# A change to a kernel

A Trainium2 kernel in Tile. Each change is traced through the code before it is run; then its result is given, and at the end why.

## The inputs

From the reference program:

~~~python
D_MODEL = 2048
BATCH = 1
SEQ = 256
DEPTH = 2
HEAD_DIM = 64
N_HEADS_A = D_MODEL // HEAD_DIM
N_KV_A = N_HEADS_A // 8
GROUP_A = N_HEADS_A // N_KV_A
N_HEADS_B = D_MODEL // HEAD_DIM
WINDOW = 128
BLOCK = 128
D_FF = 4 * D_MODEL
N_MIXERS = 2
N_A_LAYERS = (DEPTH + 1) // 2
N_B_LAYERS = DEPTH // 2
RMS_EPS = 1e-5
kernel_name = "hybrid_swa_sink_alibi_stickbreaking_sqrelu"
_drawn_inputs = setup_inputs
def setup_inputs(seed: int = 0) -> dict:
    key = jax.random.key(seed)
    ks = jax.random.split(key, 12)
    d = D_MODEL
    qkv_a = (N_HEADS_A + 2 * N_KV_A) * HEAD_DIM
    qkv_b = 3 * N_HEADS_B * HEAD_DIM
    x = jax.random.normal(ks[0], (BATCH, SEQ, d), jnp.float32)
    a_w_qkv = jax.random.normal(ks[1], (N_A_LAYERS, d, qkv_a), jnp.float32) * d ** -0.5
    a_w_o = jax.random.normal(ks[2], (N_A_LAYERS, N_HEADS_A * HEAD_DIM, d), jnp.float32) * (N_HEADS_A * HEAD_DIM) ** -0.5
    a_sinks = jax.random.normal(ks[3], (N_A_LAYERS, N_HEADS_A), jnp.float32) * 0.5
    b_w_qkv = jax.random.normal(ks[4], (N_B_LAYERS, d, qkv_b), jnp.float32) * d ** -0.5
    b_w_o = jax.random.normal(ks[5], (N_B_LAYERS, N_HEADS_B * HEAD_DIM, d), jnp.float32) * (N_HEADS_B * HEAD_DIM) ** -0.5
    norm_mix = 1.0 + 0.02 * jax.random.normal(ks[6], (DEPTH, d), jnp.float32)
    norm_mlp = 1.0 + 0.02 * jax.random.normal(ks[7], (DEPTH, d), jnp.float32)
    mlp_w_in = jax.random.normal(ks[8], (DEPTH, d, D_FF), jnp.float32) * d ** -0.5
    mlp_w_out = jax.random.normal(ks[9], (DEPTH, D_FF, d), jnp.float32) * D_FF ** -0.5
    final_norm = 1.0 + 0.02 * jax.random.normal(ks[10], (d,), jnp.float32)
    return {"x": x, "a_w_qkv": a_w_qkv, "a_w_o": a_w_o, "a_sinks": a_sinks,
            "b_w_qkv": b_w_qkv, "b_w_o": b_w_o, "norm_mix": norm_mix,
            "norm_mlp": norm_mlp, "mlp_w_in": mlp_w_in, "mlp_w_out": mlp_w_out,
            "final_norm": final_norm}
def setup_inputs(seed=0):
    import zlib
    import numpy as np
    out = dict(_drawn_inputs(seed))
    spreads = {}
    factors = {'norm_mix': 3.948, 'final_norm': 8.187, 'a_sinks': 5.729, 'norm_mlp': 3.301}
    for name, (base, spread) in spreads.items():
        noise = np.random.default_rng([zlib.crc32(name.encode()), seed]).standard_normal(out[name].shape)
        drawn = base * np.exp(spread * noise) if base else spread * noise
        out[name] = __import__('jax').numpy.asarray(drawn.astype(out[name].dtype))
    for name, factor in factors.items():
        out[name] = (out[name] * factor).astype(out[name].dtype)
    return out
~~~

## The kernel

This version passes the check below. Lines that stand in the diff are not repeated here, as marked.

~~~python
# ... lines 1 to 4 stand in the diff
from concourse import mybir
from concourse.masks import make_identity
from concourse._compat import with_exitstack
F32 = mybir.dt.float32
F32R = mybir.dt.float32r
# ... lines 10 to 15 stand in the diff
HD = 64
NH = 32
NKV = 4
DFF = 8192
NDT = D // P
KC = 8
WC = 256
# ... lines 23 to 45 stand in the diff
    src = w[k0 * P : (k0 + KC) * P, c0 : c0 + WC].rearrange("(t p) c -> p t c", p=P)
    return [(lambda raw: raw, src)]
def query_pairs(w, k0, c0, c1):
    loads = []
    for u in range(2):
        for part, c in enumerate((c0, c1)):
            src = w[k0 * P : (k0 + KC) * P, c + u * HD : c + (u + 1) * HD].rearrange("(t p) c -> p t c", p=P)
            o = (2 * u + part) * HD
            loads.append((lambda raw, o=o: raw[:, :, o : o + HD], src))
    return loads
def paired_rows(w, gp, c0):
    loads = []
    for par in range(2):
        r0 = gp * 1024 + par * 512
        src = w[r0 : r0 + 512, c0 : c0 + WC].rearrange("(t d) c -> d t c", d=HD)
        loads.append((lambda raw, par=par: raw[par * HD : (par + 1) * HD], src))
    return loads
@with_exitstack
def trunk_kernel(ctx: ExitStack, tc, x, a_w_qkv, a_w_o, a_sinks, b_w_qkv, b_w_o, norm_mix, norm_mlp,
                 mlp_w_in, mlp_w_out, final_norm, out):
# ... lines 66 to 100 stand in the diff
    make_identity(nc, ident)
    ones = const.tile([P, P], F32, name="ones")
    nc.vector.memset(ones, 1.0)
# ... lines 104 to 115 stand in the diff
        else:
            sq = stat.tile([P, S], F32, name="sq", tag="ta", bufs=3)
            nc.scalar.activation(out=sq, in_=src, func=AF.Square)
            nc.vector.tensor_add(out=acc, in0=acc, in1=sq)
    def rsqrt(sums, n, name):
        v = stat.tile([P, n], F32, name=f"v{n}", tag="tb", bufs=3)
        nc.vector.tensor_scalar(out=v, in0=sums, scalar1=1.0 / D, scalar2=EPS, op0=ALU.mult, op1=ALU.add)
        s = stat.tile([P, n], F32, name=f"s{n}", tag="tb", bufs=3)
        nc.scalar.sqrt(s, v)
        nc.vector.reciprocal(out=s, in_=s)
        a = stat.tile([P, n], F32, name=f"a{n}", tag="tb", bufs=3)
        nc.vector.tensor_mul(out=a, in0=s, in1=s)
        nc.vector.tensor_mul(out=a, in0=a, in1=v)
        nc.vector.tensor_scalar(out=a, in0=a, scalar1=-0.5, scalar2=1.5, op0=ALU.mult, op1=ALU.add)
        r = stat.tile([P, n], F32, name=name, bufs=2)
        nc.vector.tensor_mul(out=r, in0=s, in1=a)
        return r
    def row_scale(acc):
        b = bank("pt", 1)
        nc.tensor.matmul(b[:, :S], lhsT=ones, rhs=acc, start=True, stop=True)
        return rsqrt(b[:, :S], S, "rbc")
    def col_scale(acc):
        b = bank("pt", 1)
        for tt in range(2):
# ... lines 140 to 174 stand in the diff
        nc.scalar.copy(out=low, in_=b[:, S:])
        t = stat.tile([P, S], F32, name=name, tag="tb", bufs=3)
        nc.vector.tensor_add(out=t, in0=b[:, :S], in1=low)
        return t
    def split(hi, lo, src):
        nc.scalar.copy(out=hi, in_=src)
        nc.vector.tensor_tensor(out=lo, in0=src, in1=hi.bitcast(F32), op=ALU.subtract)
    def scaled(tmp, b, r, name):
        t = summed(tmp, b)
        f = tmp.tile([P, S], F32, name=f"{name}f", bufs=2)
        nc.vector.tensor_mul(out=f, in0=t, in1=r)
        hl = tmp.tile([P, 2, S], F32R, name=f"{name}hl", bufs=2)
        split(hl[:, 0, :], hl[:, 1, :], f)
        return f, hl
    def residual(tmp, b, dt):
        t = stat.tile([P, S], F32, name="res", tag="ta", bufs=3)
        nc.vector.tensor_add(out=t, in0=b[:, :S], in1=xT[:, dt, :])
# ... lines 192 to 217 stand in the diff
        for hh in range(2):
            p = pT[hh]
            nc.tensor.matmul(o, lhsT=vh(hh, 0), rhs=p[:, :, 0:S], start=(hh == 0), stop=False)
            nc.tensor.matmul(ov[:, :, P:], lhsT=vh(hh, 1), rhs=p[:, :, S:], start=False, stop=False)
            nc.tensor.matmul(o[:, :S], lhsT=vl(hh, 0), rhs=p[:, 0, 0:S], start=False, stop=False)
            nc.tensor.matmul(o[:, P:S], lhsT=vl(hh, 1), rhs=p[:, 0, S:], start=False, stop=(hh == 1))
        t = summed(tmp, o)
        split(attnT[:, i, 0, :], attnT[:, i, 1, :], t)
    def head_scores(hh, qf, q, kf, k):
        rows = slice(hh * HD, (hh + 1) * HD)
        b = bank("s", 2)
        nc.tensor.matmul(b[:, :S], lhsT=q[rows, 0, P:], rhs=k[rows, 0, :], start=True, stop=False)
        nc.tensor.matmul(b[:, :S], lhsT=q[rows, 1, P:], rhs=k[rows, 0, :], start=False, stop=False)
        nc.tensor.matmul(b[:, :S], lhsT=q[rows, 0, P:], rhs=k[rows, 1, :], start=False, stop=True)
        nc.tensor.matmul(b[:, S : S + P], lhsT=qf[rows, :P], rhs=kf[rows, :P], start=True, stop=True)
        return b
    def transposed(tmp, p):
        b = bank("pt", 1)
        for n, src in enumerate((p[:, S : S + P], p[:, 0:P], p[:, P:S])):
            nc.tensor.transpose(b[:, n * P : (n + 1) * P], src, ident)
        pT = tmp.tile([P, 2, 3 * P], F32R, name="pT", bufs=3)
        split(pT[:, 0, :], pT[:, 1, :], b[:, : 3 * P])
# ... lines 240 to 256 stand in the diff
        nc.gpsimd.iota(dist[:, :S], pattern=[[-1, S]], base=P, channel_multiplier=1,
                       allow_small_or_imprecise_dtypes=True)
        nc.gpsimd.affine_select(out=dist[:, :S], in_=dist[:, :S], pattern=[[-1, S]], compare_op=ALU.is_ge,
                                fill=BIG, base=P, channel_multiplier=1)
        nc.gpsimd.affine_select(out=dist[:, :S], in_=dist[:, :S], pattern=[[1, S]], compare_op=ALU.is_gt,
                                fill=BIG, base=0, channel_multiplier=-1)
        nc.gpsimd.tensor_copy(out=dist[:, S:], in_=dist[:, P:S])
# ... lines 264 to 275 stand in the diff
            vf = stat.tile([P, 2, 2, HD], F32, name="vf", tag="tb", bufs=3)
# ... lines 277 to 331 stand in the diff
                if hf == 1:
                    acc = new_acc()
                for j in range(8):
                    banks = proj(32, h)
                    for u in range(2):
                        dt = 2 * j + u
# ... lines 338 to 360 stand in the diff
                                fill=-BIG, base=0, channel_multiplier=1)
        attnT = tmp.tile([P, NDT, 2, S], F32R, name="attnT")
        vpads = [tmp.tile([P, 2, 2, 2, 3, HD], F32R, name=f"vpad{n}") for n in range(2)]
        rests = [tmp.tile([P, S + P + 2], F32, name=f"rest{n}") for n in range(2)]
# ... lines 365 to 373 stand in the diff
                nc.vector.scalar_tensor_tensor(out=vf.rearrange("p g u d -> p (g u d)"), in0=b[:, :S],
                                               scalar=rc[:, 2 * tt : 2 * tt + 1], in1=low, op0=ALU.mult, op1=ALU.add)
# ... lines 376 to 401 stand in the diff
    for c in range(2):
        tiles = slice(c * NDT // 2, (c + 1) * NDT // 2)
        for tt in range(2):
            y = xT[:, tiles, tt * P : (tt + 1) * P]
            if tt:
                nc.scalar.activation(out=y, in_=y, func=AF.Copy, scale=rc[:, 2 * tt : 2 * tt + 1])
            else:
                nc.vector.tensor_scalar_mul(out=y, in0=y, scalar1=rc[:, 2 * tt : 2 * tt + 1])
            nc.sync.dma_start(out=out[tt * P : (tt + 1) * P].rearrange("t (d p) -> t d p", p=P)[:, tiles], in_=y)
_INS = ["x", "a_w_qkv", "a_w_o", "a_sinks", "b_w_qkv", "b_w_o", "norm_mix", "norm_mlp", "mlp_w_in", "mlp_w_out",
        "final_norm"]
_OUTS = [((1, S, D), "float32")]
def kernel(**inputs):
    import numpy as _np
    import concourse.bacc as _bacc
    import concourse.tile as _tile
    from concourse import mybir as _mybir
    from concourse.bass_utils import run_bass_kernel_spmd as _run
    nc = _bacc.Bacc("TRN2", target_bir_lowering=False, num_devices=1)
    arrays, args = {}, []
    for name in _INS:
        a = _np.ascontiguousarray(inputs[name])
        arrays[f"in_{name}_dram"] = a
        args.append(nc.dram_tensor(f"in_{name}_dram", a.shape, _mybir.dt.from_np(a.dtype), kind="ExternalInput").ap())
    for i, (shape, dtype) in enumerate(_OUTS):
        dt = _mybir.dt.from_np(_np.dtype(dtype))
        args.append(nc.dram_tensor(f"out_{i}_dram", shape, dt, kind="ExternalOutput").ap())
    with _tile.TileContext(nc) as tc:
        trunk_kernel(tc, *args)
    r = _run(nc, [arrays], core_ids=[0])
    got = tuple(r.results[0][f"out_{i}_dram"] for i in range(len(_OUTS)))
    return got[0]
~~~

## The check

Each version is built for the chip and then run in the instruction-level simulator with its race detector on. The run must end, and the outputs must be finite and agree with the reference within bounds. A version can fail by a data race, a semaphore race, a deadlock, NaN or inf, wrong values, a read of memory that it has not written, or a refusal by the build. The simulator fills memory that was never written with NaN and refuses most reads of bytes that still belong to an earlier tile. Tile gives a tile its slot at its first write; tiles of one tag take their slots in the order in which the code first writes them, while other ready work may be reordered; a deadlock over slots is found when the kernel is built.

## Change 1, to the kernel above

~~~diff
--- before.py
+++ after.py
@@ -1,4 +1,5 @@
 import math
+from collections import deque
 from contextlib import ExitStack
 import concourse.bass as bass
 import concourse.tile as tile
@@ -10,6 +11,7 @@
 AF = mybir.ActivationFunctionType
 ALU = mybir.AluOpType
 AX = mybir.AxisListType
+ET = mybir.EngineType
 P = 128
 S = 256
 D = 2048
@@ -23,23 +25,28 @@
 HALF = DFF // 2
 EPS = 1e-5
 BIG = 1e30
-PREFETCH = 2
+AHEAD = 2
+RAWS = 3
 class WeightStream:
     def __init__(self, nc, pool, specs):
         self.nc, self.pool, self.specs = nc, pool, specs
-        self.tiles, self.used = [], 0
-    def _emit(self, loads):
-        nc = self.nc
-        raw = self.pool.tile([P, KC, WC], F32, name="wraw", bufs=3)
-        for place, src in loads:
-            nc.sync.dma_start(out=place(raw), in_=src)
-        wt = self.pool.tile([P, 2, KC, WC], F32R, name="wsplit", bufs=PREFETCH + 1)
+        self.raws, self.tiles, self.used, self.ahead = [], [], 0, 0
+    def load(self):
+        if len(self.raws) < len(self.specs):
+            raw = self.pool.tile([P, KC, WC], F32, name="wraw", bufs=RAWS)
+            for place, src in self.specs[len(self.raws)]:
+                self.nc.sync.dma_start(out=place(raw), in_=src)
+            self.raws.append(raw)
+    def split(self):
+        nc, raw = self.nc, self.raws[len(self.tiles)]
+        wt = self.pool.tile([P, 2, KC, WC], F32R, name="wsplit", bufs=AHEAD + 1)
         nc.scalar.copy(out=wt[:, 0], in_=raw)
         nc.vector.tensor_tensor(out=wt[:, 1], in0=raw, in1=wt[:, 0].bitcast(F32), op=ALU.subtract)
         self.tiles.append(wt)
+        self.load()
     def next(self):
-        while len(self.tiles) < min(self.used + PREFETCH + 1, len(self.specs)):
-            self._emit(self.specs[len(self.tiles)])
+        while len(self.tiles) < min(self.used + self.ahead + 1, len(self.specs)):
+            self.split()
         self.used += 1
         return self.tiles[self.used - 1]
 def plain(w, k0, c0):
@@ -66,35 +73,50 @@
     nc = tc.nc
     x, out = x[0], out[0]
     wqa, woa, wqb, wob = a_w_qkv[0], a_w_o[0], b_w_qkv[0], b_w_o[0]
+    halves = (0, KC)
+    def columns(w):
+        cs = range(0, D, WC)
+        return [(k, c) for k in halves for c in cs[:2]] + [(k, c) for c in cs[2:] for k in halves]
     specs = []
-    for c0 in (D, D + 256):
-        specs += [plain(wqa, k, c0) for k in (0, KC)]
+    for c0 in (D, D + WC):
+        specs += [plain(wqa, k, c0) for k in halves]
     for gp in range(2):
         for i in range(0, 8, 2):
             c0 = gp * 1024 + i * HD
-            specs += [query_pairs(wqa, k, c0, c0 + 512) for k in (0, KC)]
-    for c0 in range(0, D, WC):
-        specs += [paired_rows(woa, gp, c0) for gp in range(2)]
+            specs += [query_pairs(wqa, k, c0, c0 + 512) for k in halves]
+    specs += [paired_rows(woa, k // KC, c0) for k, c0 in columns(woa)]
     def mlp_specs(l):
         r = []
         for hf in range(2):
             for c0 in range(hf * HALF, (hf + 1) * HALF, WC):
-                r += [plain(mlp_w_in[l], k, c0) for k in (0, KC)]
+                r += [plain(mlp_w_in[l], k, c0) for k in halves]
             for c0 in range(0, D, WC):
                 r += [plain(mlp_w_out[l], hf * 32 + k, c0) for k in range(0, 32, KC)]
         return r
     specs += mlp_specs(0)
     for c0 in range(0, D, WC):
         for base in (2 * D, D, 0):
-            specs += [plain(wqb, k, base + c0) for k in (0, KC)]
-    for c0 in range(0, D, WC):
-        specs += [plain(wob, k, c0) for k in (0, KC)]
+            specs += [plain(wqb, k, base + c0) for k in halves]
+    specs += [plain(wob, k, c0) for k, c0 in columns(wob)]
     specs += mlp_specs(1)
     const = ctx.enter_context(tc.tile_pool(name="const", bufs=1))
     stat = ctx.enter_context(tc.tile_pool(name="stat", bufs=1))
     wpool = ctx.enter_context(tc.tile_pool(name="wpool", bufs=3))
     psum = ctx.enter_context(tc.tile_pool(name="psum", bufs=1, space=bass.MemoryType.PSUM))
+    ctx.enter_context(tc.manual_schedule(engines={ET.PE, ET.Activation, ET.DVE}))
     W = WeightStream(nc, wpool, specs)
+    side = deque()
+    def between():
+        if side:
+            for stage in side.popleft():
+                stage()
+    def at(*stages):
+        for n, stage in stages:
+            side.append([stage])
+            side.extend([] for _ in range(n))
+    def drain():
+        while side:
+            between()
     def bank(tag, bufs):
         return psum.tile([P, 512], F32, name=tag, bufs=bufs)
     ident = const.tile([P, P], F32, name="ident")
@@ -104,12 +126,13 @@
     xT = const.tile([P, NDT, S], F32, name="xT")
     xg = const.tile([P, NDT, 2, S], F32R, name="xg")
     gains = const.tile([P, 5, NDT], F32, name="gains")
-    def prep(dt, layer_gain, src, acc):
+    def prep(dt, layer_gain, src, acc=None):
         g = gains[:, layer_gain, dt : dt + 1]
         nc.scalar.activation(out=xg[:, dt, 0, :], in_=src, func=AF.Copy, scale=g)
         nc.vector.scalar_tensor_tensor(out=xg[:, dt, 1, :], in0=src, scalar=g, in1=xg[:, dt, 0, :].bitcast(F32),
                                        op0=ALU.mult, op1=ALU.subtract)
-        squares(dt, src, acc)
+        if acc is not None:
+            squares(dt, src, acc)
     def squares(dt, src, acc):
         if dt == 0:
             nc.scalar.activation(out=acc, in_=src, func=AF.Square)
@@ -140,35 +163,41 @@
             nc.tensor.matmul(b[:, 2 * tt : 2 * tt + 2], lhsT=acc[:, tt * P : (tt + 1) * P], rhs=ones[:, :2],
                              start=(tt == 0), stop=(tt == 1))
         return rsqrt(b[:, :4], 4, "rcol")
+    def two_banks():
+        return [bank("m", 4) for _ in range(2)]
+    def chunk(banks, c, nk, act):
+        wt = W.next()
+        for t in range(KC):
+            kt = c * KC + t
+            last = kt == nk - 1
+            for j in range(2):
+                wh, wl = [wt[:, u, t, j * P : (j + 1) * P] for u in range(2)]
+                ops = [(banks[j], wh, act[:, kt, :, :]), (banks[j][:, :S], wl, act[:, kt, 0, :])]
+                if last:
+                    ops.reverse()
+                for n, (o, w, a) in enumerate(ops):
+                    nc.tensor.matmul(o, lhsT=w, rhs=a, start=(kt == 0 and n == 0), stop=(last and n == 1))
+            between()
     def proj(nk, act):
-        banks = [bank("m", 4) for _ in range(2)]
+        banks = two_banks()
         for c in range(nk // KC):
-            wt = W.next()
-            for t in range(KC):
-                kt = c * KC + t
-                for j in range(2):
-                    wh, wl = [wt[:, u, t, j * P : (j + 1) * P] for u in range(2)]
-                    last = kt == nk - 1
-                    ops = [(banks[j], wh, act[:, kt, :, :]), (banks[j][:, :S], wl, act[:, kt, 0, :])]
-                    if last:
-                        ops.reverse()
-                    for n, (o, w, a) in enumerate(ops):
-                        nc.tensor.matmul(o, lhsT=w, rhs=a, start=(kt == 0 and n == 0), stop=(last and n == 1))
+            chunk(banks, c, nk, act)
         return banks
     def proj_v(act):
-        banks = [bank("m", 4) for _ in range(2)]
+        banks = two_banks()
         for c in range(NDT // KC):
             wt = W.next()
             for t in range(KC):
                 kt = c * KC + t
+                last = kt == NDT - 1
                 for tt in range(2):
                     ah, al = [act[:, kt, u, tt * P : (tt + 1) * P] for u in range(2)]
-                    last = kt == NDT - 1
                     ops = [(banks[tt], ah, wt[:, :, t, :]), (banks[tt][:, :S], al, wt[:, 0, t, :])]
                     if last:
                         ops.reverse()
                     for n, (o, a, w) in enumerate(ops):
                         nc.tensor.matmul(o, lhsT=a, rhs=w, start=(kt == 0 and n == 0), stop=(last and n == 1))
+                between()
         return banks
     def summed(tmp, b, name="t"):
         low = stat.tile([P, S], F32, name="low", tag="ta", bufs=3)
@@ -192,26 +221,54 @@
         nc.vector.tensor_add(out=xT[:, dt, :], in0=b[:, S:], in1=t)
     def new_acc():
         return stat.tile([P, S], F32, name="acc", bufs=2)
+    scale = {}
     with tc.tile_pool(name="start", bufs=1) as start:
         grow = start.tile([5 * NDT, P], F32, name="grow")
         nc.scalar.dma_start(out=grow[0 : 2 * NDT], in_=norm_mix.rearrange("l (t p) -> (l t) p", p=P))
         nc.scalar.dma_start(out=grow[2 * NDT : 4 * NDT], in_=norm_mlp.rearrange("l (t p) -> (l t) p", p=P))
         nc.scalar.dma_start(out=grow[4 * NDT : 5 * NDT], in_=final_norm.rearrange("(t p) -> t p", p=P))
         xin = [start.tile([P, D], F32, name=f"xin{tt}") for tt in range(2)]
-        for c in range(4):
+        for hf in range(2):
+            cols = slice(hf * D // 2, (hf + 1) * D // 2)
             for tt in range(2):
-                nc.sync.dma_start(out=xin[tt][:, c * 512 : (c + 1) * 512],
-                                  in_=x[tt * P : (tt + 1) * P, c * 512 : (c + 1) * 512])
+                nc.sync.dma_start(out=xin[tt][:, cols], in_=x[tt * P : (tt + 1) * P, cols])
+            W.load()
+        for _ in range(RAWS - 2):
+            W.load()
         gb = bank("pt", 1)
         nc.tensor.transpose(gb[:, : 5 * NDT], grow, ident[: 5 * NDT, : 5 * NDT])
         nc.vector.tensor_copy(out=gains.rearrange("p l t -> p (l t)"), in_=gb[:, : 5 * NDT])
-        acc = new_acc()
-        for dt in range(NDT):
+        def turn(dt):
             b = bank("s", 2)
             for tt in range(2):
                 nc.tensor.transpose(b[:, tt * P : (tt + 1) * P], xin[tt][:, dt * P : (dt + 1) * P], ident)
-            nc.vector.tensor_copy(out=xT[:, dt, :], in_=b[:, :S])
-            prep(dt, 0, xT[:, dt, :], acc)
+            prep(dt, 0, b[:, :S])
+            if dt % 2:
+                nc.scalar.copy(out=xT[:, dt, :], in_=b[:, :S])
+            else:
+                nc.vector.tensor_copy(out=xT[:, dt, :], in_=b[:, :S])
+        sums = stat.tile([P, 4], F32, name="sums")
+        nc.gpsimd.memset(sums, 1.0)
+        def scales():
+            junk = start.tile([P, D], F32, name="junk")
+            for tt in range(2):
+                nc.scalar.activation(out=junk, in_=xin[tt], func=AF.Square, accum_out=sums[:, 2 * tt : 2 * tt + 1])
+            scale["col"] = rsqrt(sums, 4, "rcol")
+            b = bank("pt", 1)
+            for tt in range(2):
+                diag = start.tile([P, P], F32, name="diag", bufs=2)
+                nc.vector.tensor_scalar_mul(out=diag, in0=ident, scalar1=scale["col"][:, 2 * tt : 2 * tt + 1])
+                nc.tensor.matmul(b[:, tt * P : (tt + 1) * P], lhsT=ones, rhs=diag, start=(tt == 0), stop=(tt == 1))
+            scale["row"] = stat.tile([P, S], F32, name="rbc", bufs=2)
+            nc.scalar.copy(out=scale["row"], in_=b[:, :S])
+        for dt in range(KC):
+            turn(dt)
+        W.split()
+        for dt in range(KC, NDT):
+            side.append([lambda dt=dt: turn(dt)])
+        at((1, scales), (0, W.split))
+        keys = proj(NDT, xg)
+        W.ahead = AHEAD
     def heads_out(tmp, pT, vh, vl, attnT, i):
         o = bank("o", 1)
         ov = o.rearrange("p (u q) -> p u q", u=2)
@@ -240,17 +297,34 @@
         return pT
     def out_proj(tmp, attnT, gain):
         acc = new_acc()
-        for j in range(8):
-            banks = proj(NDT, attnT)
+        def ended(j, banks):
             for u in range(2):
                 residual(tmp, banks[u], 2 * j + u)
                 prep(2 * j + u, gain, xT[:, 2 * j + u, :], acc)
+        first = [two_banks(), two_banks()]
+        for c in range(2):
+            for j in range(2):
+                chunk(first[j], c, NDT, attnT)
+                if c:
+                    ended(j, first[j])
+        drain()
+        for j in range(2, 8):
+            ended(j, proj(NDT, attnT))
         return acc
+    def rescale(acc, col=False):
+        def row():
+            scale["row"] = row_scale(acc)
+        def column():
+            scale["col"] = col_scale(acc)
+        side.extend([] for _ in range(5))
+        at((0, row))
+        if col:
+            at((0, column))
+    def query_scale():
+        r8 = stat.tile([P, S], F32, name="r8")
+        nc.vector.tensor_scalar_mul(out=r8, in0=scale["row"], scalar1=1.0 / math.sqrt(HD))
+        return r8
     with tc.tile_pool(name="attn_a", bufs=1) as tmp:
-        r = row_scale(acc)
-        rc = col_scale(acc)
-        r8 = stat.tile([P, S], F32, name="r8")
-        nc.vector.tensor_scalar_mul(out=r8, in0=r, scalar1=1.0 / math.sqrt(HD))
         sinks = tmp.tile([P, NH], F32, name="sinks")
         nc.scalar.dma_start(out=sinks, in_=a_sinks.to_broadcast([P, NH]))
         dist = tmp.tile([P, 3 * P], F32, name="dist")
@@ -264,12 +338,14 @@
         attnT = tmp.tile([P, NDT, 2, S], F32R, name="attnT")
         kf = tmp.tile([P, 2, S], F32, name="kfa")
         k = tmp.tile([P, 2, 2, S], F32R, name="ka")
-        for gp, b in enumerate(proj(NDT, xg)):
+        r, rc = scale["row"], scale["col"]
+        for gp, b in enumerate(keys):
             t = summed(tmp, b)
             nc.vector.tensor_mul(out=kf[:, gp, :], in0=t, in1=r)
             split(k[:, gp, 0, :], k[:, gp, 1, :], kf[:, gp, :])
+        r8 = query_scale()
         vpad = tmp.tile([P, 2, 2, 2, 3, HD], F32R, name="vpad")
-        nc.vector.memset(vpad.bitcast(F32), 0.0)
+        nc.gpsimd.memset(vpad.bitcast(F32), 0.0)
         for tt, b in enumerate(proj_v(xg)):
             low = stat.tile([P, S], F32, name="low", tag="ta", bufs=3)
             nc.scalar.activation(out=low, in_=b[:, S:], func=AF.Copy, scale=rc[:, 2 * tt : 2 * tt + 1])
@@ -277,55 +353,65 @@
             nc.vector.scalar_tensor_tensor(out=vf.rearrange("p g u d -> p (g u d)"), in0=b[:, :S],
                                            scalar=rc[:, 2 * tt : 2 * tt + 1], in1=low, op0=ALU.mult, op1=ALU.add)
             split(vpad[:, 0, tt, :, 0::2, :], vpad[:, 1, tt, :, 0::2, :], vf)
+        def head_pair(gp, i, qf, q):
+            heads = (gp * 16 + i, gp * 16 + 8 + i)
+            st = {}
+            blocks = (slice(0, S), slice(S, S + P))
+            def scores():
+                sc = st["sc"] = tmp.tile([P, 2, 3 * P], F32, name="sc", bufs=2)
+                for hh in range(2):
+                    b = head_scores(hh, qf, q, kf[:, gp, :], k[:, gp])
+                    nc.vector.scalar_tensor_tensor(out=sc[:, hh, :], in0=dist,
+                                                   scalar=-(2.0 ** (-8.0 * (heads[hh] + 1) / NH)),
+                                                   in1=b[:, : 3 * P], op0=ALU.mult, op1=ALU.add)
+                mx = tmp.tile([P, 2, 3], F32, name="mx", bufs=2)
+                nc.vector.tensor_reduce(out=mx, in_=sc.rearrange("p h (b k) -> p h b k", k=P), axis=AX.X, op=ALU.max)
+                nc.vector.tensor_max(out=mx[:, :, 1], in0=mx[:, :, 0], in1=mx[:, :, 1])
+                nm = tmp.tile([P, 2, 2], F32, name="nm", bufs=2)
+                es = st["es"] = tmp.tile([P, 2, 2], F32, name="es", bufs=2)
+                den = st["den"] = tmp.tile([P, 2, 2], F32, name="den", bufs=2)
+                for hh in range(2):
+                    snk = sinks[:, heads[hh] : heads[hh] + 1]
+                    nc.vector.tensor_scalar(out=nm[:, hh, :], in0=mx[:, hh, 1:3], scalar1=snk, scalar2=-1.0,
+                                            op0=ALU.max, op1=ALU.mult)
+                    nc.scalar.activation(out=es[:, hh, :], in_=nm[:, hh, :], func=AF.Exp, bias=snk, scale=1.0)
+                    for blk, cols in enumerate(blocks):
+                        nc.scalar.activation(out=sc[:, hh, cols], in_=sc[:, hh, cols], func=AF.Exp,
+                                             bias=nm[:, hh, blk : blk + 1], scale=1.0,
+                                             accum_out=den[:, hh, blk : blk + 1])
+            def normalise():
+                sc, den = st["sc"], st["den"]
+                nc.vector.tensor_add(out=den, in0=den, in1=st["es"])
+                nc.vector.reciprocal(out=den, in_=den)
+                for hh in range(2):
+                    for blk, cols in enumerate(blocks):
+                        nc.vector.tensor_scalar_mul(out=sc[:, hh, cols], in0=sc[:, hh, cols],
+                                                    scalar1=den[:, hh, blk : blk + 1])
+            def turned(hh):
+                st[hh] = transposed(tmp, st["sc"][:, hh, :])
+            def values():
+                def vpart(part):
+                    return lambda hh, kt: vpad[:, part, kt, gp, hh : hh + 2, :]
+                heads_out(tmp, (st[0], st[1]), vpart(0), vpart(1), attnT, gp * 8 + i)
+            return scores, normalise, lambda: turned(0), lambda: turned(1), values
         for gp in range(2):
             for i in range(0, 8, 2):
                 banks = proj(NDT, xg)
-                for u in range(2):
-                    qf, q = scaled(tmp, banks[u], r8, "q")
-                    heads = (gp * 16 + i + u, gp * 16 + 8 + i + u)
-                    sc = tmp.tile([P, 2, 3 * P], F32, name="sc", bufs=2)
-                    for hh in range(2):
-                        b = head_scores(hh, qf, q, kf[:, gp, :], k[:, gp])
-                        nc.vector.scalar_tensor_tensor(out=sc[:, hh, :], in0=dist,
-                                                       scalar=-(2.0 ** (-8.0 * (heads[hh] + 1) / NH)),
-                                                       in1=b[:, : 3 * P], op0=ALU.mult, op1=ALU.add)
-                    mx = tmp.tile([P, 2, 3], F32, name="mx", bufs=2)
-                    nc.vector.tensor_reduce(out=mx, in_=sc.rearrange("p h (b k) -> p h b k", k=P), axis=AX.X, op=ALU.max)
-                    nc.vector.tensor_max(out=mx[:, :, 1], in0=mx[:, :, 0], in1=mx[:, :, 1])
-                    nm = tmp.tile([P, 2, 2], F32, name="nm", bufs=2)
-                    es = tmp.tile([P, 2, 2], F32, name="es", bufs=2)
-                    den = tmp.tile([P, 2, 2], F32, name="den", bufs=2)
-                    for hh in range(2):
-                        snk = sinks[:, heads[hh] : heads[hh] + 1]
-                        nc.vector.tensor_scalar(out=nm[:, hh, :], in0=mx[:, hh, 1:3], scalar1=snk, scalar2=-1.0,
-                                                op0=ALU.max, op1=ALU.mult)
-                        nc.scalar.activation(out=es[:, hh, :], in_=nm[:, hh, :], func=AF.Exp, bias=snk, scale=1.0)
-                        for blk, cols in enumerate((slice(0, S), slice(S, S + P))):
-                            nc.scalar.activation(out=sc[:, hh, cols], in_=sc[:, hh, cols], func=AF.Exp,
-                                                 bias=nm[:, hh, blk : blk + 1], scale=1.0,
-                                                 accum_out=den[:, hh, blk : blk + 1])
-                    nc.vector.tensor_add(out=den, in0=den, in1=es)
-                    nc.vector.reciprocal(out=den, in_=den)
-                    pT = []
-                    for hh in range(2):
-                        for blk, cols in enumerate((slice(0, S), slice(S, S + P))):
-                            nc.vector.tensor_scalar_mul(out=sc[:, hh, cols], in0=sc[:, hh, cols],
-                                                        scalar1=den[:, hh, blk : blk + 1])
-                        pT.append(transposed(tmp, sc[:, hh, :]))
-                    def vpart(part):
-                        return lambda hh, kt: vpad[:, part, kt, gp, hh : hh + 2, :]
-                    heads_out(tmp, pT, vpart(0), vpart(1), attnT, gp * 8 + i + u)
+                drain()
+                a, b = [head_pair(gp, i + u, *scaled(tmp, banks[u], r8, "q")) for u in range(2)]
+                side.append([])
+                at((1, a[0]), (0, b[0]), (1, a[1]), (0, a[2]), (0, b[1]), (1, a[3]), (0, b[2]), (0, b[3]), (1, a[4]), (0, b[4]))
         acc = out_proj(tmp, attnT, 2)
     def mlp(layer, next_gain, acc):
+        rescale(acc)
         with tc.tile_pool(name=f"mlp{layer}", bufs=1) as tmp:
-            r = row_scale(acc)
             h = tmp.tile([P, 32, 2, S], F32R, name="h")
             for hf in range(2):
                 for j in range(16):
                     banks = proj(NDT, xg)
                     for u in range(2):
                         t = summed(tmp, banks[u])
-                        nc.vector.scalar_tensor_tensor(out=t, in0=t, scalar=0.0, in1=r, op0=ALU.max, op1=ALU.mult)
+                        nc.vector.scalar_tensor_tensor(out=t, in0=t, scalar=0.0, in1=scale["row"], op0=ALU.max, op1=ALU.mult)
                         sq = stat.tile([P, S], F32, name="hsq", tag="tb", bufs=3)
                         nc.scalar.activation(out=sq, in_=t, func=AF.Square)
                         split(h[:, 2 * j + u, 0, :], h[:, 2 * j + u, 1, :], sq)
@@ -338,23 +424,23 @@
                         residual(tmp, banks[u], dt)
                         if hf == 1 and next_gain == 4:
                             squares(dt, xT[:, dt, :], acc)
-                            finish(dt)
+                            at((2, finish(dt)))
                         elif hf == 1:
                             prep(dt, next_gain, xT[:, dt, :], acc)
+            drain()
         return acc
     def finish(dt):
         g = stat.tile([P, S], F32, name="xgain", tag="tb", bufs=3)
         nc.scalar.activation(out=g, in_=xT[:, dt, :], func=AF.Copy, scale=gains[:, 4, dt : dt + 1])
-        b = bank("s", 2)
-        for tt in range(2):
-            nc.tensor.transpose(b[:, tt * P : (tt + 1) * P], g[:, tt * P : (tt + 1) * P], ident)
-        nc.scalar.copy(out=xT[:, dt, :], in_=b[:, :S])
+        def turned():
+            b = bank("s", 2)
+            for tt in range(2):
+                nc.tensor.transpose(b[:, tt * P : (tt + 1) * P], g[:, tt * P : (tt + 1) * P], ident)
+            nc.scalar.copy(out=xT[:, dt, :], in_=b[:, :S])
+        return turned
     acc = mlp(0, 1, acc)
+    rescale(acc, col=True)
     with tc.tile_pool(name="attn_b", bufs=1) as tmp:
-        r = row_scale(acc)
-        rc = col_scale(acc)
-        r8 = stat.tile([P, S], F32, name="r8")
-        nc.vector.tensor_scalar_mul(out=r8, in0=r, scalar1=1.0 / math.sqrt(HD))
         later = tmp.tile([P, 2, P], F32, name="later")
         nc.gpsimd.memset(later, 0.0)
         nc.gpsimd.affine_select(out=later, in_=later, pattern=[[0, 2], [-1, P]], compare_op=ALU.is_gt,
@@ -365,9 +451,41 @@
         for n in range(2):
             nc.gpsimd.memset(vpads[n].bitcast(F32), 0.0)
             nc.gpsimd.memset(rests[n], 1.0)
+        def head_pair(j, u, kt, qt):
+            st = {}
+            def scores():
+                for hh in range(2):
+                    b = head_scores(hh, qt[0], qt[1], kt[0], kt[1])
+                    nc.vector.tensor_add(out=b[:, P : 3 * P], in0=b[:, P : 3 * P], in1=later.rearrange("p u k -> p (u k)"))
+                    beta = tmp.tile([P, 3 * P], F32, name="beta", bufs=2)
+                    nc.scalar.activation(out=beta, in_=b[:, : 3 * P], func=AF.Sigmoid)
+                    keep = tmp.tile([P, 3 * P], F32, name="keep", bufs=2)
+                    nc.scalar.activation(out=keep, in_=b[:, : 3 * P], func=AF.Sigmoid, scale=-1.0)
+                    st[hh] = beta, keep
+            def stick(hh):
+                beta, keep = st[hh]
+                rest = rests[hh]
+                for c0, n, o in ((0, S, 0), (S, P, S + 1)):
+                    rev = keep[:, c0 : c0 + n][:, ::-1]
+                    nc.vector.tensor_tensor_scan(out=rest[:, o : o + n][:, ::-1], data0=rev, data1=rev, initial=1.0,
+                                                 op0=ALU.mult, op1=ALU.bypass)
+                    nc.vector.tensor_mul(out=beta[:, c0 : c0 + n], in0=beta[:, c0 : c0 + n],
+                                         in1=rest[:, o + 1 : o + 1 + n])
+            def turned(hh):
+                st[hh] = transposed(tmp, st[hh][0])
+            def values():
+                def vpart(part):
+                    return lambda hh, kt: vpads[j % 2][:, part, kt, u, hh : hh + 2, :]
+                heads_out(tmp, (st[0], st[1]), vpart(0), vpart(1), attnT, 2 * j + u)
+            return scores, lambda: stick(0), lambda: stick(1), lambda: turned(0), lambda: turned(1), values
         for j in range(8):
             vpad = vpads[j % 2]
-            for tt, b in enumerate(proj_v(xg)):
+            vbanks = proj_v(xg)
+            if j == 0:
+                drain()
+                r, rc = scale["row"], scale["col"]
+                r8 = query_scale()
+            for tt, b in enumerate(vbanks):
                 low = stat.tile([P, S], F32, name="low", tag="ta", bufs=3)
                 nc.scalar.activation(out=low, in_=b[:, S:], func=AF.Copy, scale=rc[:, 2 * tt : 2 * tt + 1])
                 vf = stat.tile([P, 2, 2, HD], F32, name="vf", tag="tb", bufs=3)
@@ -376,26 +494,11 @@
                 split(vpad[:, 0, tt, :, 0::2, :], vpad[:, 1, tt, :, 0::2, :], vf)
             ks = [scaled(tmp, b, r, "k") for b in proj(NDT, xg)]
             qs = [scaled(tmp, b, r8, "q") for b in proj(NDT, xg)]
+            drain()
+            side.append([])
             for u in range(2):
-                pT = []
-                for hh in range(2):
-                    b = head_scores(hh, qs[u][0], qs[u][1], ks[u][0], ks[u][1])
-                    nc.vector.tensor_add(out=b[:, P : 3 * P], in0=b[:, P : 3 * P], in1=later.rearrange("p u k -> p (u k)"))
-                    beta = tmp.tile([P, 3 * P], F32, name="beta", bufs=2)
-                    nc.scalar.activation(out=beta, in_=b[:, : 3 * P], func=AF.Sigmoid)
-                    keep = tmp.tile([P, 3 * P], F32, name="keep", bufs=2)
-                    nc.scalar.activation(out=keep, in_=b[:, : 3 * P], func=AF.Sigmoid, scale=-1.0)
-                    rest = rests[hh]
-                    for c0, n, o in ((0, S, 0), (S, P, S + 1)):
-                        rev = keep[:, c0 : c0 + n][:, ::-1]
-                        nc.vector.tensor_tensor_scan(out=rest[:, o : o + n][:, ::-1], data0=rev, data1=rev, initial=1.0,
-                                                     op0=ALU.mult, op1=ALU.bypass)
-                        nc.vector.tensor_mul(out=beta[:, c0 : c0 + n], in0=beta[:, c0 : c0 + n],
-                                             in1=rest[:, o + 1 : o + 1 + n])
-                    pT.append(transposed(tmp, beta))
-                def vpart(part):
-                    return lambda hh, kt: vpad[:, part, kt, u, hh : hh + 2, :]
-                heads_out(tmp, pT, vpart(0), vpart(1), attnT, 2 * j + u)
+                a = head_pair(j, u, ks[u], qs[u])
+                at((1, a[0]), (1, a[1]), (1, a[2]), (0, a[3]), (1, a[4]), (1, a[5]))
         acc = out_proj(tmp, attnT, 3)
     acc = mlp(1, 4, acc)
     rc = col_scale(acc)
~~~

### Trace

1. Hunks in order.
 - Imports: `deque`, `ET`.
 - `WeightStream`: split into `load` (tag `wraw`, 3 slots) and `split` (tag `wsplit`, 3 slots); the look-ahead is now variable.
 - Specs: `columns` reorders `woa` and `wob`.
 - `manual_schedule` on PE, Activation and DVE; the queue `side` with `between`, `at`, `drain`.
 - `prep`: optional `acc`.
 - `chunk`, `two_banks`, `proj`, `proj_v`: a `between()` after each kt.
 - Start: x in halves, `turn`, `sums`, `scales`, `junk`, `diag`, early `keys`.
 - `out_proj`: two column pairs interleaved over four `m` banks.
 - `rescale`, `query_scale`.
 - Layer A: `vpad` memset moved to gpsimd, and a staged `head_pair`.
 - `mlp`: deferred row scale and deferred `finish`.
 - Layer B: staged `head_pair`.

2. Weight stream. Three loads precede any split: one per half of x, plus `range(RAWS - 2)`, which is one. `split` n reads `raws[n]`, then loads raw n+3 into the slot just read. The first `W.split()` makes tile 0. `keys` chunk 0 wants 0+0+1 = 1 tile and has it. Chunk 1 wants 2 and splits tile 1. The queued `W.split` makes tile 2. Then `ahead` is 2, and `proj_v` with used=2 splits tiles 3 and 4 into the slots of tiles 0 and 1, whose matmuls are already emitted. Later, tile u+2 takes the slot of tile u-1, also finished. At the end, `min(..., len(self.specs))` bounds it. This closes.

3. Does `keys` read `xg` before it is written? `turn(0..7)` runs first. The queue holds `turn(8)` to `turn(15)`, then `scales`, an empty entry and `W.split`. The eight calls in chunk 0 run all eight turns, so chunk 1 (kt 8..15) finds its data. `turn(0..7)` reads xin columns 0..1023, the first half loaded. `prep` reads the PSUM bank from ACT and DVE, both legal, with one PSUM input per DVE instruction.

4. The first scale. `sums` is [P,4], set to 1.0 by gpsimd; `accum_out` fills columns 0 and 2, so all four columns are defined and positive. `rc` is read at `2 * tt`. For the row form, `ones.T @ diag` gives r[n] in every partition. The second matmul has start=False on columns 128..255, whose written-bits the first start cleared, so it overwrites: the Trainium skill's PSUM page says a matmul without first_mm overwrites where the bit is clear. The values are right.

5. Spec order against consumption. `columns` gives (0,c0),(0,c1),(8,c0),(8,c1), then pairs. `out_proj` runs c=0 with j=0,1, then c=1 with j=0,1, then `proj` for j=2..7. This matches for `woa` (`k // KC` is gp) and for `wob`. `first` holds four `m` banks and the earlier ones are already read by `scaled`. The interleaved groups lie in different banks, so no start clears another's bits.

6. Layer A queue. Entries: 0 empty, a0 at 1, b0 at 3, a1 at 4, a2 at 6, b1 at 7, a3 at 8, b2 at 10, b3 at 11, a4 at 12, b4 at 14; 15 in all. One `proj` has 16 calls, so everything is done before the next `scaled` takes the two `qf` and `qhl` slots. After the last pair, the two c=0 chunks of `out_proj` make 16 calls while reading kt 0..7; attnT[14] and attnT[15] are written before c=1 reads them. `sc`, `es` and `den` hold a and b in two slots each. `values` binds gp and i through the arguments.

7. Tag `pT` in layer A: `bufs=3`, but a2, a3, b2 and b3 make four tiles before a4 reads the first. Is this a deadlock? The fourth tile's first write is the ACT copy in b3, which waits for PE to finish with the first tile in a4. PE order after b3's transposes: the kt=12 matmuls, then a4. b3's transposes need bank `pt`, freed by b2's split, which stands before b3 on ACT and DVE. The kt=12 matmuls use a weight tile split before kt=8 and `m` banks already held. a4 needs bank `o`, freed by the previous pair's `summed`, and the tiles of a2 and a3, all earlier on ACT and DVE. Nothing PE needs lies behind the blocked ACT copy. So PE reaches a4, the slot comes free, and ACT goes on. In `out_proj`, b3 falls after kt=3 of the second chunk and a4 after kt=4, again with no `W.next` between. There is no cycle if the order is held per engine; a single order across all three engines would block here. The printed lines name only a set of engines.

8. Layer B queue: one empty plus 2×11 = 23 entries. u=0: scores at 1, sticks at 3 and 5, transposes at 7 and 8, values at 10. u=1: 12, 14, 16, 18, 19, 21. `beta` and `keep` have two slots; u=1 scores come after u=0's transposes. `pT`'s fourth tile comes after values at 10. Next j: `proj_v` and the K `proj` make 32 calls before `ks` is rewritten. `vpads[j % 2]` alternates, and j is an argument.

9. Last j of layer B: entry 21 writes attnT[15] at call 22. The c=0 chunks take calls 1..16; in c=1, j=0, the kt=15 matmul is the 24th, after call 23. attnT[14] is written at call 11 and read by matmul 23. Both writes precede their reads.

10. Deferred scales. `rescale` puts five empties, then `row` (and `column`). In `mlp`, `row` runs at call 6 of the first 16-call `proj`, before `scale["row"]` is used. In B, `drain()` after `proj_v` precedes `r, rc`. `acc`, `rbc` and `rcol` have two slots, each reused after its old readers. `r8` is rewritten only after layer A's readers.

11. `finish`: `g` takes tag `tb` (3 slots) with the transpose deferred. Two are outstanding per j, and the next `proj(32, h)` makes 32 calls for six entries; the final `drain()` handles the last. `squares` reads xT before `turned` overwrites it.

12. Space: `start` gains `junk` (8 KiB) and `diag` (1 KiB). It closes before attn_a opens, whose `attnT` alone is 32 KiB. PSUM stays 4+2+1+1 = 8 banks. `nc.gpsimd.memset` of `vpad` is on SBUF, hence legal.

13. Weighing: every write precedes its read in traced order, and slots free without a cycle. The riskiest access is b3's write into the fourth `pT` tile; it is closed by a4 on PE depending only on a2, a3 and older work. A build deadlock there is the remaining doubt. A pass is expected.

Verdict before the run: it passes the check (chance of passing: 71 in 100).

### Result

The version passed the check.

## Why change 1 passed

A near version deadlocked:

~~~text
DeadlockException: Deadlock detected!
Tile wsplit_266 (needed by I-267, InstTensorCopy from kernel.py::43) is waiting for a slot of tag 'wsplit' (without tag= or offset=, a tile's tag is its name) of pool 'wpool' (bufs=3); all of that tag's slots are held by wsplit_158, wsplit_166, wsplit_254.
Tile wraw_269 (needed by I-270, InstDMACopy from kernel.py::38) is waiting for a slot of tag 'wraw' (without tag= or offset=, a tile's tag is its name) of pool 'wpool' (bufs=3); all of that tag's slots are held by wraw_161, wraw_169, wraw_257.
If the tiles on a line above must be live at the same time, raise bufs= for their tag or give some of them another tag.
[cut]
~~~

From that version to this one:

~~~diff
--- before.py
+++ after.py
@@ -31,5 +31,5 @@
     def __init__(self, nc, pool, specs):
         self.nc, self.pool, self.specs = nc, pool, specs
-        self.raws, self.tiles, self.used = [], [], 0
+        self.raws, self.tiles, self.used, self.ahead = [], [], 0, 0
     def load(self):
         if len(self.raws) < len(self.specs):
@@ -46,5 +46,5 @@
         self.load()
     def next(self):
-        while len(self.tiles) < min(self.used + AHEAD + 1, len(self.specs)):
+        while len(self.tiles) < min(self.used + self.ahead + 1, len(self.specs)):
             self.split()
         self.used += 1
@@ -267,6 +267,7 @@
         for dt in range(KC, NDT):
             side.append([lambda dt=dt: turn(dt)])
-        at((0, W.split), (0, scales))
+        at((1, scales), (0, W.split))
         keys = proj(NDT, xg)
+        W.ahead = AHEAD
     def heads_out(tmp, pT, vh, vl, attnT, i):
         o = bank("o", 1)
~~~

The near version stopped in the weight stream at the start. With `self.ahead` at 0, chunk 1 of `keys` splits only tile 1. The queued `W.split` then makes tile 2, which takes the third and still unused `wsplit` slot. It also comes after `scales`, in the order `at((1, scales), (0, W.split))`.

In the near version `next` used `AHEAD`. Chunk 0 raised the count to three tiles, and chunk 1 split tile 3 into tile 0's slot. The queued `W.split`, run after kt=8, wanted tile 4 in tile 1's slot, but chunk 1 still reads tile 1 for kt 9..15. By this count `wsplit_266` is likely tile 4, and the holders `wsplit_158`, `wsplit_166` and `wsplit_254` are tiles 1, 2 and 3.

`scales` followed one call later. Its Square stands behind the blocked split copy on ScalarE, while its `diag` matmuls stand on PE before kt=10..15. PE waits for `scales`, `scales` for the copy, and the copy for PE. `wraw_269` is the same wait one step on.

The rule comes from the message (a slot must be free) and from the code's order on each engine. Either edit alone would likely break the cycle; not run.

On a chip. No chip run of this version is shown, and a pass in the simulator leaves that open.

The trace in hindsight. The forecast was right. Step 2 decided it: "The queued `W.split` makes tile 2" recounts correctly as the third of three slots. Step 3 lists `scales` ahead of `W.split`, but no step asks what a blocked split would do to the `diag` matmuls, which is the cycle the near version met. Step 13 ranked the fourth `pT` tile highest instead.

The recounts hold: 15 entries in layer A, 23 in layer B, call 22 before matmul 24, and 8 PSUM banks.

Step 7 rests partly on a guess about `manual_schedule`, whose body is not printed. The result settles its doubt: the fourth `pT` tile does not deadlock the build.

To carry over. When a tile-making stage is queued between matmuls under a fixed engine order, count the tiles live at that call. If its slot belongs to the chunk in progress, check whether a later stage on the same engine feeds PE before that chunk ends.
